# A change to a kernel

A Trainium2 kernel in raw Bass. Each change is traced through the code before it is run; then its result is given, and at the end why.

## The inputs

From the reference program:

~~~python
D_MODEL = 1024
BATCH = 1
SEQ = 1024
DEPTH = 1
N_ATTN_HEADS = 8
HEAD_DIM = 64
ATTN_WIDTH = N_ATTN_HEADS * HEAD_DIM
CONV_GROUPS = 8
CONV_WIDTH = 512
CONV_K = 3
D_FF = 4 * D_MODEL
PLE_DIM = 256
Q_BLOCK = 128
EPS = 1e-6
SPLIT_SIZES = (ATTN_WIDTH, ATTN_WIDTH, ATTN_WIDTH, CONV_WIDTH, CONV_WIDTH, CONV_WIDTH, D_MODEL, D_MODEL)
SPLIT_POINTS = tuple(int(v) for v in np.cumsum(SPLIT_SIZES)[:-1])
D_IN = sum(SPLIT_SIZES)
NSA_HEADS = 8
NSA_KV = 2
NSA_REP = NSA_HEADS // NSA_KV
RWKV_HEADS = 8
NSA_WIDTH = NSA_HEADS * HEAD_DIM
RWKV_WIDTH = RWKV_HEADS * HEAD_DIM
MIX_WIDTH = NSA_WIDTH + RWKV_WIDTH
KV_WIDTH = NSA_KV * HEAD_DIM
ROPE_DIM = HEAD_DIM // 4
ROPE_THETA = 500000.0
CMP_BLOCK = 32
CMP_STRIDE = 16
CMP_HIDDEN = 256
SEL_BLOCK = 64
SEL_TOPK = 8
WINDOW = 512
DECAY_RANK = 64
ICLR_RANK = 64
RWKV_SHIFT_WIDTH = 3 * RWKV_WIDTH + DECAY_RANK + ICLR_RANK
IN_WIDTH = sum(IN_SIZES)
SCALE = HEAD_DIM ** -0.5
RMS_EPS = 1e-6
GN_EPS = 64e-5
NEG_INF = -1e30
def setup_inputs(seed=0):
    out = dict(first_inputs(seed))
    for name, value in second_inputs(seed + 1).items():
        if name != "x":
            out[name + "_2"] = value
    return out
def setup_inputs(seed=0):
    import zlib
    import numpy as np
    out = dict(_drawn_inputs(seed))
    spreads = {}
    factors = {'g_ple': 8.0,
     'cmp_pos_k_2': 8.0,
     'cmp_w1_k_2': 6.308,
     'cmp_w2_k_2': 6.256,
     'cmp_pos_v_2': 8.0,
     'decay_up_2': 8.0,
     'k_k_2': 8.0,
     'k_a_2': 4.018,
     'gn_w_2': 4.798,
     'gn_b_2': 8.0}
    for name, (base, spread) in spreads.items():
        noise = np.random.default_rng([zlib.crc32(name.encode()), seed]).standard_normal(out[name].shape)
        drawn = base * np.exp(spread * noise) if base else spread * noise
        out[name] = __import__('jax').numpy.asarray(drawn.astype(out[name].dtype))
    for name, factor in factors.items():
        out[name] = (out[name] * factor).astype(out[name].dtype)
    return out
~~~

## The kernel

This version passes the check below. Parts that the changes do not touch are left out, as marked.

~~~python
import numpy as np
from contextlib import ExitStack
import concourse.bass as bass
from concourse import mybir
F32 = mybir.dt.float32
F32R = mybir.dt.float32r
ALU = mybir.AluOpType
ACT = mybir.ActivationFunctionType
AX = mybir.AxisListType.X
class Shared:
    def __init__(self, nc=None, io=None, ps=None, sem=None, view=None, data=None, sums=0, gates=0):
        self.nc, self.io, self.ps = nc, io, ps
        self.sem, self.view, self.data = sem, view, data
        self.sums, self.gates = sums, gates
P = 128
S = 1024
D = 1024
KT = D // P
HALF = 512
# ... lines 20 to 25 left out
SLOT = 2048
VG = 256 + 24
RING = 3
# ... lines 29 to 85 left out
ORDER, START = weight_order()
XT_AT = 0
HT_AT = 8192
RING_AT = 16384
CA_AT = RING_AT + RING * SLOT
CP_AT = CA_AT + 1024
DA_AT = CP_AT + 3072
ARENA = 53192
DA = ARENA - DA_AT
HI_AT = DA - 2 * SLOT
# ... lines 96 to 107 left out
class Count:
    def __init__(self, sem):
        self.sem, self.n = sem, 0
    def inc(self, ins):
        ins.then_inc(self.sem, 1)
        self.n += 1
        return self.n
def build(nc, io):
    with ExitStack() as ctx:
        gn_eps = ctx.enter_context(nc.sbuf_tensor("gn_eps", [P, 1], F32))[:, :]
        eps = ctx.enter_context(nc.sbuf_tensor("eps", [P, 1], F32))[:, :]
        base = -(-nc.sbuf_base // 64) * 64
        ps = ctx.enter_context(nc.psum_tensor("ps", [P, 8 * 512], F32))
        def sem(name):
            return ctx.enter_context(nc.semaphore(name))
# ... lines 123 to 134 left out
        def view(at, *shape):
            n = int(np.prod(shape))
            start, tensor = [(start, tensor) for start, end, tensor in areas if start <= at and at + n <= end][0]
            return shaped(tensor[:, at - start:at - start + n], shape)
# ... lines 139 to 143 left out
        def data(at, *shape):
            return view(DA_AT + at, *shape)
        k = Shared(nc=nc, io=io, ps=ps, sem=sem, view=view, data=data)
        k.part, k.data_part = part, lambda at, *shape: part(DA_AT + at, *shape)
        k.bank = lambda b, n=512: ps[:, b * 512:b * 512 + n]
# ... lines 149 to 152 left out
        k.used = {}
# ... lines 154 to 162 left out
        k.piece_used = []
# ... lines 164 to 168 left out
def load_weights(k, sp, last):
    for u in range(k.loaded, min(last, len(ORDER))):
        if u >= RING:
            used, value = k.used[u - RING]
# ... lines 173 to 177 left out
class Tiles:
    def __init__(self, k, name, readers, banks=4):
        self.k, self.readers, self.banks = k, readers, banks
        self.filled = k.sem(f"{name}_filled")
        self.emptied = {r: k.sem(f"{name}_emptied_{r}") for r in ("a", "v") if r in readers}
        self.rank, seen = [], {"a": 0, "v": 0}
        for r in readers:
            seen[r] += 1
            self.rank.append(seen[r])
    def bank(self, n, width=512):
        return self.k.bank(n % self.banks, width)
# ... lines 189 to 191 left out
    def may_read(self, eng, n):
        eng.wait_ge(self.filled, n + 1)
    def read(self, ins, n):
        ins.then_inc(self.emptied[self.readers[n]], 1)
def norm_scratch(k):
    return (view_cp(k, 0), view_cp(k, 512)), view_cp(k, 1024), view_cp(k, 1536), view_cp(k, 2048), view_cp(k, 2560)
# ... lines 198 to 205 stand in the diff
        for n, pieces in enumerate(of_tile):
            for piece in pieces:
                if piece not in index:
                    index[piece] = self.base + len(self.what)
                    self.what.append(piece)
                self.last[index[piece]] = n
            self.of_tile.append([index[piece] for piece in pieces])
        for i in range(len(self.what)):
# ... lines 214 to 220 stand in the diff
    def whole(self, p):
        return self.k.view(self.at(p), SLOT // 2)
    def lo(self, p):
        return self.k.part(self.at(p), SLOT // 2)
    def may_split(self, p, n, limit):
        if p >= self.base + len(self.what) or n == 0 and p - self.base >= limit:
            return False
        if p - self.places >= self.base and self.last[p - self.places] >= n:
            return False
        unit = self.what[p - self.base][0]
        return not (unit >= RING and self.k.used[unit - RING][0] is self.filled and self.k.used[unit - RING][1] > n)
    def split_ahead(self, eng, n, limit=4):
        while self.may_split(self.next, n, limit):
            p = self.next
            if p >= 4:
                eng.wait_ge(*self.k.piece_used[p - self.places])
            block_landed(self.k, eng, self.what[p - self.base][0])
            cast = eng.copy if eng is self.k.nc.scalar else eng.tensor_copy
            cast(self.hi(p), self.whole(p)).then_inc(self.k.hi_ready, 1)
            self.next += 1
    def lower_ahead(self, eng, n):
        end = self.lowered
        while self.may_split(end, n, self.places):
            end += 1
        self.lower(eng, end - self.base)
    def lower(self, g, upto=None):
        end = self.base + (len(self.what) if upto is None else upto)
        first, self.lowered = self.lowered, end
        for p in range(first, end):
            g.wait_ge(self.k.hi_ready, p + 1)
            g.tensor_tensor(self.lo(p), self.whole(p), self.hi(p).bitcast(F32), ALU.subtract).then_inc(self.k.lo_ready, 1)
    def ready(self, pe, n):
        pe.wait_ge(self.k.lo_ready, max(self.of_tile[n]) + 1)
def split_tile(k, v, hi, lo, whole):
    v.wait_ge(k.vec.sem, k.vec.inc(v.tensor_copy(hi, whole)))
    return v.tensor_tensor(lo, whole, hi.bitcast(F32), ALU.subtract)
def three_passes(pe, out, pairs):
    for i, ((ah, al), (bh, bl), wait) in enumerate(pairs):
# ... lines 259 to 278 left out
def input_phase(k):
# ... lines 280 to 284 left out
    sg = (k.data(20480, HALF), view_cp(k, 2560))
# ... lines 286 to 290 left out
    turned = [k.view(XT_AT + 7172, 512)] + [view_cp(k, 1024 + 512 * i) for i in range(3)]
    kept_gates = k.view(HT_AT, 2, 8, HALF)
    branches, yc_lo, o_lo = k.data_part(8192, 8, HALF), k.data_part(4096, 4, S), k.data_part(0, 4, S)
    sq, acc, root, rstd, _ = norm_scratch(k)
# ... lines 295 to 301 left out
    at = {d: n for n, d in enumerate(dense)}
    N = len(dense)
    TAIL = 4
    tiles = Tiles(k, "in", ["v" if s in ("cc", "cb") else "a" for _, s, _ in dense], banks=3)
# ... lines 306 to 314 left out
    pieces = Pieces(k, tiles.filled, [units_of(*d) for d in dense])
    for n, d in enumerate(dense):
        for unit, _ in units_of(*d):
# ... lines 318 to 322 left out
    last = [c == 0 for _, i, c in chunks]
# ... lines 324 to 330 left out
    sem = k.sem
# ... lines 332 to 335 left out
    k.kept = [sem(f"gates_kept{i}") for i in range(2)]
    gate_tiles = [d for d in dense if d[1] in ("ga", "gc") and at[d] < N - 2]
    z_ready, keep_ready, beta_ready, w_ready = sem("z_ready"), sem("keep_ready"), sem("beta_ready"), sem("weight_ready")
    turn_mm, turn_read, av_mm, o_read = sem("weight_turned"), sem("turned_read"), sem("values_done"), sem("o_read")
    conv_done = sem("conv_done")
    k.branch_ready, k.gates_in = sem("branches_split"), [sem(f"gates_in{i}") for i in range(5)]
    def rows(e):
        return slice(64 * e, 64 * e + 64)
# ... lines 344 to 609 left out
                    v.tensor_copy(ident_r, k.const("ident")).then_inc(const_ready, 1)
# ... lines 611 to 634 left out
def stream_phase(k):
# ... lines 636 to 644 left out
    sg = k.view(HT_AT, 2, 8, HALF)
# ... lines 646 to 651 left out
    sq, acc, root, rstd, tmp = norm_scratch(k)
# ... lines 653 to 665 left out
    plan = [(st, h, i, s, m) for st, h in stages for i, (s, m) in enumerate(parts[st])]
    at = {(st, h, s, m): n for n, (st, h, _, s, m) in enumerate(plan)}
# ... lines 668 to 694 left out
    for st, h, i, s, m in plan:
# ... lines 696 to 700 left out
        if (st, h, i) in residual_at:
            half, _, ts = residual_at[st, h, i]
# ... lines 703 to 706 left out
    for st, h, i, _, _ in plan:
        fresh += sum(by_vector for _, _, _, by_vector in squares_at[st, h, i])
        for half, t in gated_at.get((st, h, i), ()):
# ... lines 710 to 712 left out
    tiles = Tiles(k, "st", [reader(s, m) for _, _, _, s, m in plan])
    def unit(st, h, s, m):
        if st == "pp":
            return START["pp"]
        base = START[st, h]
# ... lines 718 to 726 left out
    pieces = Pieces(k, tiles.filled, [split_of(st, h, s, m) for st, h, _, s, m in plan])
    for n, (st, h, _, s, m) in enumerate(plan):
        for one, _ in split_of(st, h, s, m):
# ... lines 730 to 743 left out
    with nc.Block() as block:
# ... lines 745 to 896 left out
        def _(v):
# ... lines 898 to 915 left out
            def low(k_hi, lo, whole_, hi):
                v.wait_ge(k.act.sem, k_hi)
                return v.tensor_tensor(lo, whole_, hi.bitcast(F32), ALU.subtract)
# ... lines 919 to 922 left out
            for n, (st, h, i, s, m) in enumerate(plan):
# ... lines 924 to 940 left out
                if here in residual_at:
                    half, gain, ts = residual_at[here]
# ... lines 943 to 949 left out
                if here in normed_at:
                    half, gain, ts = normed_at[here]
# ... lines 952 to 961 left out
                if s in ("ya", "yc"):
# ... lines 963 to 967 left out
                    if s == "yc":
                        v.wait_ge(tiles.emptied["v"], tiles.rank[n])
                        v.tensor_tensor(mix[:, m], sg[:, 0, m], g, ALU.add).then_inc(mix_sum, 1)
# ... lines 971 to 978 left out
                elif s == "up":
                    low(ff_hi[h, m], ff[:, KT + m % 8], ff_whole[:, KT + m % 8], ff[:, m % 8]).then_inc(ff_ready, 1)
                if st == "mlp" and h == 1 and 61 <= i < 63:
                    low(p_cast[i - 61], p_lo[:, i - 61], p[:, i - 61], p_hi[:, i - 61]).then_inc(h_ready, 1)
                for half, t in gated_at.get(here, ()):
                    g, x = f[:, t], k.xT[:, t, cols(half)]
# ... lines 985 to 990 stand in the diff
    q2, qr = k.data(8192, 4, S), k.data(18688, 4, S)
    kc_vc, kskw = k.data(0, 2, S), k.data(2048, 2, S)
    vsvw, gl = k.data(4096, 2, nt, P), k.data(6144, nt, 3, 8)
    mixn = k.data(12544, 4, S)
# ... lines 995 to 1011 left out
    k.last, stay = k.view(CA_AT + 816, 13), k.view(CA_AT + 832, 13)
# ... lines 1013 to 1018 left out
    def rows(g):
        return slice(64 * g, 64 * g + 64)
# ... lines 1021 to 1030 left out
    N = len(items)
# ... lines 1032 to 1037 left out
        kind, t, _ = items[i]
# ... lines 1039 to 1076 left out
    sem = k.sem
    k.h1_in, k.evicted, first_mm = sem("h1_in"), sem("projection_out"), sem("scores_first")
    k.kept_before = 16 * 15
# ... lines 1080 to 1086 left out
    t_mm, t_copied = sem("turned"), {"a": sem("turned_copied_a"), "v": sem("turned_copied_v")}
# ... lines 1088 to 1092 left out
    woven = IN3_TILES
    W = len(woven)
# ... lines 1095 to 1097 left out
    def unit_of(s, m):
        if s == "gnsa":
            return (START["nsa"] + 3 * (m // 2), m % 2)
        base = START["in3", 0]
        return {"wdad": (base, 0), "k3": (base + 1 + m, 0), "r3": (base + 1 + m, 1),
                "v3": (base + 5 + m // 2, m % 2), "grwkv": (base + 7 + m // 2, m % 2)}[s]
    pieces = Pieces(k, in3.filled, [[unit_of(s, m)] for s, m in woven], places=2)
    for n, (s, m) in enumerate(woven):
# ... lines 1106 to 1111 stand in the diff
    total = KT * (W - BEFORE)
    for x, (i, c) in enumerate(slots):
        while done < total and done * len(slots) < total * (x + 2) and i >= free_at:
# ... lines 1115 to 1123 left out
    with nc.Block() as block:
        @block.sync
        def _(sp):
            for n in range(W):
# ... lines 1128 to 1132 left out
                sp.dma_start(io["raw_keep"][:, n * HALF:(n + 1) * HALF], bounce).then_inc(k.kept[0], 16)
# ... lines 1134 to 1138 left out
        def _(pe):
            pe.wait_ge(k.cp_in, 32)
            ident = k.const("ident")
# ... lines 1142 to 1299 left out
        def _(a):
# ... lines 1301 to 1348 left out
            for i in range(N + 2):
# ... lines 1350 to 1355 left out
                if i < N:
                    copy_turned(i, slice(1 if len(of_item[i]) > 2 else 0, None))
                if i == FIRST - 1:
                    pieces.split_ahead(a, BEFORE)
# ... lines 1360 to 1365 stand in the diff
            v.wait_ge(k.rope_in, 16)
            v.wait_ge(k.spilled, 16)
            def shift_woven(n):
                s, m = woven[n]
                if s in MU_AT:
                    i = MU_AT[s] + m
                    v.wait_ge(k.evicted, len([t for t in woven[:n + 1] if t[0] in MU_AT]))
                    v.tensor_copy(k.last[:, i:i + 1], in3_bank[:, HALF - 1:HALF])
                    ins = v.scalar_tensor_tensor(bounce[:, 1:HALF], in3_bank[:, 0:HALF - 1], k.const("shift_mu_2")[:, i:i + 1],
                                                 bounce[:, 1:HALF], ALU.mult, ALU.add)
                else:
                    in3.may_read(v, n)
                    v.wait_ge(k.kept[0], k.kept_before + 16 * n)
# ... lines 1379 to 1382 left out
            def step(ins):
                v.wait_ge(k.vec.sem, k.vec.inc(ins))
# ... lines 1385 to 1462 left out
            def importance(t):
# ... lines 1464 to 1468 left out
                four = pw.rearrange("p g (b f) -> p g b f", f=4)
# ... lines 1470 to 1525 left out
            def gather(i):
# ... lines 1527 to 1533 left out
                four = lambda x: x.rearrange("p (j c) -> p j c", j=4)
                if kind == "win":
                    v.tensor_tensor(out, four(k.bank(unit_bank[kind, t])), four(bsb[:, u % 2]), ALU.mult).then_inc(o_read, 1)
# ... lines 1537 to 1542 left out
            for i in range(N + 3):
# ... lines 1544 to 1555 left out
                    select(chosen[i])
                if i == FIRST - 1:
                    pieces.lower_ahead(v, BEFORE)
# ... lines 1559 to 1564 stand in the diff
            g_.wait_ge(k.cp_in, 32)
            g_.wait_ge(k.spilled, 16)
            for i, (x, tile, h) in enumerate(swaps):
# ... lines 1568 to 1609 left out
CHUNK = 64
NCHUNK = S // CHUNK
LEVELS = 6
GN_EPS = 64e-5
DECAY = float(np.exp(-0.5))
CD = {}
_at = 0
for _name, _n in (("mask", 128), ("level", LEVELS * CHUNK), ("eye", CHUNK), ("up", 512), ("resets", 1024)):
    CD[_name] = (_at, _n)
# ... lines 1619 to 1621 left out
def gates_phase(k):
    nc, io = k.nc, k.io
    r3, k3, v3 = k.data(0, 4, S), k.data(4096, 4, S), k.data(8192, 4, S)
    mixn, KK, A, wdad = k.data(12544, 4, S), k.data(12544, 4, S), k.data(17664, 4, S), k.data(16640, 1, S)
# ... lines 1626 to 1632 stand in the diff
    plan, tiles = IN3_TILES, k.in3
# ... lines 1634 to 1653 stand in the diff
    def wide(b):
        return k.ps[:, b * 512:b * 512 + S]
    with nc.Block() as block:
        @block.sync
        def _(sp):
            kept = io["raw_keep"].rearrange("p (n c) -> p n c", c=HALF)
            def back(to, s, landed):
                first = plan.index((s, 0))
                step = 2 if s in ("k3", "r3") else 1
                sp.dma_start(to, kept[:, first:first + step * to.shape[1]:step]).then_inc(landed, 16)
            back(raw["gnsa"], "gnsa", gnsa_in)
            back(wdad[:, :, cols(0)], "wdad", wdad_in)
            sp.dma_start(k.view(CP_AT, CD_N), io["consts_d"]).then_inc(k.cp_in, 16)
            back(k3[:, :, cols(0)], "k3", k3_in)
            back(r3[:, :, cols(0)], "r3", raw_in)
            back(v3[:, :, cols(0)], "v3", raw_in)
            back(raw["grwkv"], "grwkv", raw_in)
            load_weights(k, sp, START["in3", 1] + 5)
# ... lines 1672 to 1690 stand in the diff
                s, m = plan[n - N]
                tiles.may_fill(pe, n)
                pieces.ready(pe, n)
                p = pieces.of_tile[n][0]
                pairs = [((pieces.hi(p)[:, t * P:(t + 1) * P], pieces.lo(p)[:, t * P:(t + 1) * P]),
                          (H[:, t], H[:, KT + t]), None) for t in range(KT)]
                three_passes(pe, tiles.bank(n), pairs).then_inc(tiles.filled, 1)
# ... lines 1698 to 1724 left out
            for n in range(N, 2 * N):
# ... lines 1726 to 1735 left out
                if (s, m) == ("v3", 0):
                    kk_norm(3)
                if s == "v3" and m:
# ... lines 1739 to 1744 stand in the diff
            def sigmoid_gate(n):
                s, m = plan[n - N]
                for h in range(2):
# ... lines 1748 to 1750 left out
                    elif m == 0:
                        a.wait_ge(*((gnsa_in, 32) if s == "gnsa" else (raw_in, 48)))
                    x = tiles.bank(n) if h else raw[s][:, m]
                    if s == "gnsa":
                        if g >= 2:
                            a.wait_ge(gated, g - 1)
                        a.activation(sg_nsa[:, h], x, ACT.Sigmoid).then_inc(sg_ready, 1)
                    else:
                        if m:
                            a.wait_ge(tiles.emptied["v"], at["grwkv", m - 1] + 1)
                        elif h == 0:
                            a.wait_ge(a_used, 4)
                        a.activation(sg if h == 0 else raw["gnsa"][:, m], x, ACT.Sigmoid).then_inc(sg_ready, 1)
            def keep_gate(m):
                a.wait_ge(tiles.emptied["v"], at["grwkv", m] + 1)
                for h in range(2):
                    a.dma_start(io["gate_keep"][:, m * S + h * HALF:m * S + (h + 1) * HALF],
                                raw[("grwkv", "gnsa")[h]][:, m]).then_inc(k.kept[h], 16)
            def evict(n):
# ... lines 1770 to 1772 left out
                a.activation(dest[s][:, m, cols(1)], tiles.bank(n), ACT.Identity, scale=stay[:, i:i + 1]).then_inc(k.evicted, 1)
            def square(m):
                a.wait_ge(tiles.emptied["v"], at["k3", m] + 1)
                if m == 0:
                    a.wait_ge(k3_in, 32)
                a.activation(A[:, m], k3[:, m], ACT.Square, scale=kk_[:, m:m + 1]).then_inc(kq_ready, 1)
            def norm_root(m):
                a.wait_ge(kn_mm, m + 1)
                a.activation(A[:, m], wide(4), ACT.Sqrt).then_inc(kn_root, 1)
            def iclr(m):
                a.wait_ge(a_mm, m + 1)
                a.wait_ge(kn_read, m + 1)
                a.activation(A[:, m], wide(6), ACT.Sigmoid, bias=a0[:, m:m + 1]).then_inc(a_ready, 1)
            def decay(m):
                a.wait_ge(w_mm, m + 1)
                a.activation(L[:, m], wide(4 + 2 * (m % 2)), ACT.Sigmoid, bias=w0[:, m:m + 1]).then_inc(w_read, 1)
            for n in range(N, 2 * N):
# ... lines 1790 to 1801 left out
                if s == "wdad":
                    a.wait_ge(tiles.emptied["v"], n + 1)
                    a.wait_ge(wdad_in, 32)
                    a.activation(wdad[0:64], wdad[0:64], ACT.Tanh).then_inc(tanh_done, 1)
# ... lines 1806 to 1812 left out
                if s == "k3" and m:
                    square(m)
                    norm_root(m - 1)
                if (s, m) == ("v3", 0):
# ... lines 1817 to 1822 stand in the diff
            mu, kk_, ka = k.const("shift_mu_2"), k.const("k_k_2"), k.const("k_a_2")
            def step(ins):
                v.wait_ge(k.vec.sem, k.vec.inc(ins))
            def gate(n):
                s, m = plan[n - N]
                for h in range(2):
                    g = 2 * m + h
                    x = sg_nsa[:, h] if s == "gnsa" else sg if h == 0 else raw["gnsa"][:, m]
                    v.wait_ge(sg_ready, g + 1 + (8 if s == "grwkv" else 0))
# ... lines 1832 to 1847 left out
            def normalise(m):
# ... lines 1849 to 1854 left out
                v.scalar_tensor_tensor(KK[:, m], k3[:, m], kk_[:, m:m + 1], root, ALU.mult, ALU.mult).then_inc(kn_read, 1)
            def rate(m):
                v.wait_ge(a_ready, m + 1)
                for h in range(2):
                    step(v.tensor_scalar(tmp[h], A[:, m, cols(h)], ka[:, m:m + 1], no_iclr[:, m:m + 1], ALU.mult, ALU.add))
                    step(v.tensor_tensor(k3[:, m, cols(h)], k3[:, m, cols(h)], tmp[h], ALU.mult))
                v.nop().then_inc(a_used, 1)
            def run(m):
                v.wait_ge(w_read, m + 1)
# ... lines 1864 to 1890 stand in the diff
    L, A, KK = k.view(XT_AT, 4, S), k.data(17664, 4, S), k.data(12544, 4, S)
    low = lambda at, *shape: k.view(HT_AT + at, *shape)
    high = lambda at, *shape: k.view(XT_AT + 4096 + at, *shape)
    gate = (L[:, :, 0:HALF], low(0, 4, HALF))
    mask, level = k.view(CP_AT + CD["mask"][0], P), k.view(CP_AT + CD["level"][0], LEVELS, CHUNK)
    eye = k.view(CP_AT + CD["eye"][0], CHUNK)
    def five(tile):
# ... lines 1898 to 1918 stand in the diff
        "inv_x_mm", "inv_x", "inv_w_mm", "inv_t", "inv_g"))
    x_bank, w_bank, G = (2, 4), (3, 7), (slice(0, 2), slice(2, 4))
    zs_mm, z_ready, u_mm, u_ready, y_mm, y_read, s_mm, s_ready = (
# ... lines 1922 to 1932 left out
    plan = [(h, m) for h in range(2) for m in range(8)]
    tiles = Tiles(k, "out", ["v"] * 16)
    units = [START["wout", h] + m // 2 for h, m in plan]
    pieces = Pieces(k, tiles.filled, [[(unit, m % 2)] for unit, (_, m) in zip(units, plan)])
    for n, unit in enumerate(units):
        k.used[unit] = (tiles.filled, n + 1)
# ... lines 1939 to 1954 left out
    def at(c):
        return slice(c * CHUNK, (c + 1) * CHUNK)
    def four(b, width=CHUNK):
        return k.bank(b, 4 * width).rearrange("p (m c) -> p m c", m=4)
    def half(b, at):
        return k.bank(b)[:, at:at + 2 * CHUNK].rearrange("p (m c) -> p m c", m=2)
    def bc(x, n=4):
        return x.unsqueeze(1).to_broadcast((x.shape[0], n, x.shape[1]))
    with nc.Block() as block:
        @block.sync
# ... lines 1965 to 1970 stand in the diff
                sp.wait_ge(bo_in, 4 * (h + 1))
                sp.dma_start(k3[:, :, cols(h)], part("mix_keep", h)).then_inc(mix_in[h], 16)
            sp.wait_ge(y_mm, C)
            sp.wait_ge(s_ready, C)
            kept = io["x_keep"].rearrange("p (t s) -> p t s", t=KT)
            for (ts, h), (landed, _) in zip(((slice(0, 4), 0), (slice(4, 8), 0), (slice(0, 8), 1)), x_back):
                sp.dma_start(k.xT[:, ts, cols(h)], kept[:, ts, cols(h)]).then_inc(landed, 16)
# ... lines 1978 to 1987 left out
        def _(pe):
            ident = k.const("ident")
# ... lines 1990 to 2012 left out
            def project(n):
# ... lines 2014 to 2022 left out
                three_passes(pe, tiles.bank(n), pairs).then_inc(tiles.filled, 1)
# ... lines 2024 to 2033 left out
            def group_pairs(i, bank, at, lhs, rhs):
                out = k.bank(bank)[:, at:at + 2 * CHUNK].rearrange("p (m c) -> p m c", m=2)
                for m in range(2):
                    for e in range(2):
# ... lines 2038 to 2058 stand in the diff
                    last = pe.transpose(four(1, P)[:, m], vt, ident)
                last.then_inc(turn_mm, 1)
            def value_part(c):
                pe.wait_ge(turn_read, 2 * c + 2)
# ... lines 2063 to 2088 left out
            def solve(c):
# ... lines 2090 to 2096 left out
                pairs(6, lambda m, e: gg[rows(e), c % 2, m], lambda m, e: zz[rows(e), 0, m]).then_inc(u_mm, 1)
# ... lines 2098 to 2108 left out
            def state_product(c):
                pe.wait_ge(z_ready, c + 1)
                if 8 <= c < 12:
                    pe.wait_ge(d_ready, c - 7)
                for m in range(4):
                    for e in range(2):
# ... lines 2115 to 2121 stand in the diff
                if c < C:
                    inv_x(c, 0)
                    turn(c)
# ... lines 2125 to 2157 left out
                    bonus(3 + n)
                if n == 9:
                    total(0)
# ... lines 2161 to 2168 stand in the diff
                    a.wait_ge(done, i - 1)
                a.activation(sq(i), cc(i), ACT.Square).then_inc(q2_ready, 1)
            def inverse_root(i):
                a.wait_ge(var_mm, i + 1)
                a.activation(sq(i), sums_at(1, i // 4), ACT.Ln, bias=k.gn_eps, scale=1.0 / HD).then_inc(ln_done, 1)
                a.wait_ge(ln_done, i + 1)
                a.activation(sq(i), sq(i), ACT.Exp, scale=-0.5).then_inc(root2, 1)
            def split_hi(i):
                t = i % 4
                if i < 4:
                    a.wait_ge(done, 5 + i)
                    a.copy(hi_r[:, t, cols(1)], r3[:, t, cols(1)]).then_inc(mix_hi, 1)
                else:
                    a.wait_ge(mix_in[1], 32)
                    a.copy(hi_n[:, t, cols(1)], k3[:, t, cols(1)]).then_inc(mix_hi, 1)
# ... lines 2184 to 2191 left out
            def out_root(h):
# ... lines 2193 to 2195 left out
                a.activation(root, k.bank(7), ACT.Sqrt, bias=k.eps, scale=1.0 / D).then_inc(root_done, 1)
            def exps(c):
                if c >= 2:
# ... lines 2199 to 2214 stand in the diff
                if c < C:
                    a.wait_ge(turn_mm, 2 * c + 1)
                    if c >= 2:
                        a.wait_ge(y_mm, c - 1)
                    a.copy(bkt[:, c % 2], four(0, P)).then_inc(turn_read, 1)
                    a.wait_ge(turn_mm, 2 * c + 2)
                    a.copy(uv[64:128, c % 2], four(1, P)[64:128]).then_inc(turn_read, 1)
                if c >= 1:
                    a.wait_ge(u_mm, c)
                    for e in range(2):
                        a.copy(uv[0:64, (c - 1) % 2, :, rows(e)], four(6)[rows(e)]).then_inc(u_ready, 1)
                if c < C:
                    for l in range(1, LEVELS):
                        n = (LEVELS - 1) * c + l
                        for i in range(2):
# ... lines 2230 to 2232 left out
                            a.copy(xx[:, l % 2, G[i]], half(x_bank[i], 0)).then_inc(x_ready[i], 1)
                        if l == 3 and c >= 1:
                            a.wait_ge(y_mm, c)
                            a.copy(A[:, :, at(c - 1)], four(6)).then_inc(y_read, 1)
# ... lines 2237 to 2264 left out
        def _(v):
# ... lines 2266 to 2317 left out
            def combine(c):
                v.wait_ge(zs_mm, c + 1)
                v.wait_ge(zv_ready, c + 1)
                if c >= 1:
                    v.wait_ge(u_mm, c)
                v.tensor_tensor(zz[:, 0], four(5), zv[:, c % 2], ALU.add).then_inc(z_ready, 1)
# ... lines 2324 to 2328 left out
                                ALU.mult).then_inc(s_ready, 1)
            def masked(c):
                v.wait_ge(raw_mm, c + 1)
# ... lines 2332 to 2338 stand in the diff
                    combine(c - 1)
                if c < C:
                    v.wait_ge(off_ready, LEVELS * c + 1)
# ... lines 2342 to 2344 left out
                    for i in range(2):
                        v.wait_ge(x_mm[i], LEVELS * c + 1)
                        v.tensor_tensor(tt[:, 0, G[i]], half(x_bank[i], 0), bc(eye, 2), ALU.add).then_inc(t_ready[i], 1)
                    v.wait_ge(zv_mm, c + 1)
                    v.tensor_copy(zv[:, c % 2], four(0)).then_inc(zv_ready, 1)
# ... lines 2350 to 2394 left out
                    scale_out(0)
            take(15)
            scale_out(1)
# ... lines 2398 to 2419 stand in the diff
                n = k.pool.inc(g.tensor_tensor(r3[:, m, here], r3[:, m, here], k3[:, m, here], ALU.mult))
                g.wait_ge(k.pool.sem, n)
                g.tensor_scalar(r3[:, m, here], r3[:, m, here], rk[:, m:m + 1], None, ALU.mult).then_inc(bo_in, 1)
            def add_square(n):
# ... lines 2424 to 2427 left out
                if m == 0:
                    g.tensor_copy(oacc[h], osq[n % 2]).then_inc(acc_ready, 1)
# ... lines 2430 to 2436 stand in the diff
                g.wait_ge(mab_ready, c + 1)
                for l in range(LEVELS):
                    if c >= 2:
                        g.wait_ge(x_mm[1], LEVELS * (c - 1))
                    g.tensor_tensor(off[:, c % 2, l], mab[:, c % 2], bc(level[:, l]), ALU.mult).then_inc(off_ready, 1)
# ... lines 2442 to 2450 left out
def pack(inputs):
# ... lines 2452 to 2457 left out
    def tiles(w, c0, n=256):
# ... lines 2459 to 2487 left out
        blocks["gnsa", j] = tiles(w2["gnsa"], j * 256)
        blocks["grwkv", j] = tiles(w2["grwkv"], j * 256)
        blocks["v3", j] = tiles(w2["v"], j * 256)
# ... lines 2491 to 2501 left out
    blocks["wdad", 0] = tiles(w2["wdad"], 0, 128)
# ... lines 2503 to 2515 left out
        at, n = CA[name]
# ... lines 2517 to 2532 left out
        at, n = CC[name]
# ... lines 2534 to 2549 left out
    for base in (0, 64):
# ... lines 2551 to 2562 left out
    at = CD["level"][0]
# ... lines 2564 to 2567 left out
    cd[:, CD["eye"][0]:CD["eye"][0] + 64] = np.tile(np.eye(64), (2, 1))
# ... lines 2569 to 2573 left out
def kernel(**inputs):
# ... lines 2575 to 2578 left out
    io = {name[3:]: nc.dram_tensor(name, a.shape, F32, kind="ExternalInput").ap() for name, a in arrays.items()}
    for name, n in KEPT.items():
        io[name] = nc.dram_tensor(name, (P, n), F32, kind="Internal").ap()
    io["out"] = nc.dram_tensor("out_T", (D, S), F32, kind="ExternalOutput").ap()
# ... lines 2583 to 2585 left out
~~~

## The check

Each version is built for the chip and then run in the instruction-level simulator with its race detector on. The run must end, and the outputs must be finite and agree with the reference within bounds. A version can fail by a data race, a semaphore race, a deadlock, NaN or inf, wrong values, a read of memory that it has not written, or a refusal by the build. The simulator fills memory that was never written with NaN and refuses most reads of bytes that still belong to an earlier tile. The race detector takes semaphore waits and drains, with what follows from them, as order. Queue order serves between TensorE's matmuls and transposes, except in the row-tile case below; on another engine it does not order a compute instruction's write after an earlier compute instruction's read, whatever the distance. It also counts as data races, when nothing orders them, two engines on one PSUM bank and 32-partition quadrant, reads included; two matmuls from different row tiles of one tiling mode into one bank and quadrant; and two Pool instructions in which different Q7 cores both read or both write the same 16 partitions, the cores being counted from each operand's start partition. A wait on an engine's compute instruction covers its earlier compute instructions. Most reads of SBUF or PSUM bytes last written under another tensor's name are refused, padding included.

## Change 1, to the kernel above

~~~diff
--- before.py
+++ after.py
@@ -198,8 +198,8 @@
 def view_cp(k, at, n=512):
     return k.view(CP_AT + at, n)
 class Pieces:
-    def __init__(self, k, filled, of_tile, places=4):
-        self.k, self.base, self.filled, self.places = k, len(k.piece_used), filled, places
+    def __init__(self, k, filled, of_tile, places=4, turned=0):
+        self.k, self.base, self.filled, self.places, self.turned = k, len(k.piece_used), filled, places, turned
         self.what, self.last = [], {}
         index = {}
         self.of_tile = []
@@ -214,7 +214,7 @@
             k.piece_used.append((filled, self.last[self.base + i] + 1))
         self.next = self.lowered = self.base
     def hi(self, p):
-        return self.k.data_part(HI_AT + (4 - self.places + p % self.places) * (SLOT // 2), SLOT // 2)
+        return self.k.data_part(HI_AT + (4 - self.places + (p + self.turned) % self.places) * (SLOT // 2), SLOT // 2)
     def at(self, p):
         unit, half = self.what[p - self.base]
         return RING_AT + (unit % RING) * SLOT + half * (SLOT // 2)
@@ -985,6 +985,10 @@
                     v.wait_ge(tiles.emptied["a"], tiles.rank[at["gate", half, "gate", t]])
                     step(v.tensor_tensor(g, g, pp_out[half][:, t], ALU.mult))
                     v.tensor_tensor(x, x, g, ALU.add).then_inc(x_new, 1)
+def later_piece(s, m):
+    base = START["in3", 1]
+    return {"gnsa": (base + m // 2, m % 2), "wdad": (base + 2, 0), "k3": (base + 3 + m, 0), "r3": (base + 3 + m, 1),
+            "v3": (base + 7 + m // 2, m % 2), "grwkv": (base + 9 + m // 2, m % 2)}[s]
 def nsa_phase(k):
     nc, io = k.nc, k.io
     nt = S // P
@@ -1106,6 +1110,10 @@
         k.used[unit_of(s, m)[0]] = (in3.filled, n + 1)
     for i, j in enumerate((1, 2, 4, 5)):
         k.used[START["nsa"] + j] = (hid_mm, i + 1)
+    k.later_pieces = Pieces(k, in3.filled, [[] for _ in range(W)] + [[later_piece(s, m)] for s, m in woven], turned=1)
+    for n, (s, m) in enumerate(woven):
+        k.used[later_piece(s, m)[0]] = (in3.filled, W + n + 1)
+    assert k.later_pieces.base % 4 == 1
     BEFORE, FIRST = 4, 3
     slots = [(i, 2 if len(of_item[i]) > 2 else 0) for i in range(FIRST, place["sel", 5, 3])]
     steps, ends_tile, done, free_at = {}, {}, 0, -1
@@ -1360,6 +1368,9 @@
                 for n in ends_tile.get(i, ()):
                     scale_woven(n)
                     pieces.split_ahead(a, n + 1)
+                    if n == W - 1:
+                        a.wait_ge(in3.filled, W)
+                        k.later_pieces.split_ahead(a, 0, limit=2)
         @block.vector
         def _(v):
             v.wait_ge(k.cp_in, 32)
@@ -1559,6 +1570,8 @@
                 for n in ends_tile.get(i, ()):
                     shift_woven(n)
                     pieces.lower_ahead(v, n + 1)
+                    if n == W - 1:
+                        k.later_pieces.lower(v, 2)
         @block.gpsimd
         def _(g_):
             g_.wait_ge(k.rope_in, 16)
@@ -1626,7 +1639,7 @@
     L = k.view(XT_AT, 4, S)
     raw = {"gnsa": k.view(XT_AT + 4096, 4, HALF), "grwkv": k.view(XT_AT + 6144, 4, HALF)}
     sg_nsa = k.data(18688, 2, HALF)
-    sg, tmp = view_cp(k, 2560), (view_cp(k, 2560), k.data(21760, HALF))
+    sg, tmp = k.data(16640, HALF), (view_cp(k, 2560), k.data(21760, HALF))
     up, resets = k.view(CP_AT + CD["up"][0], 512), k.view(CP_AT + CD["resets"][0], S)
     stay, no_iclr = k.view(CA_AT + 832, 13), k.view(CP_AT + 2128, 4)
     H = k.part(HT_AT, 16, HALF)
@@ -1634,20 +1647,16 @@
     N = len(plan)
     at = {p: N + n for n, p in enumerate(plan)}
     dest = {"r3": r3, "k3": k3, "v3": v3, "wdad": wdad}
-    def piece_of(s, m):
-        base = START["in3", 1]
-        return {"gnsa": (base + m // 2, m % 2), "wdad": (base + 2, 0), "k3": (base + 3 + m, 0), "r3": (base + 3 + m, 1),
-                "v3": (base + 7 + m // 2, m % 2), "grwkv": (base + 9 + m // 2, m % 2)}[s]
-    pieces = Pieces(k, tiles.filled, [[] for _ in range(N)] + [[piece_of(s, m)] for s, m in plan])
-    for s, m in plan:
-        k.used[piece_of(s, m)[0]] = (tiles.filled, at[s, m] + 1)
+    pieces = k.later_pieces
     sem = k.sem
     sg_ready, gated = sem("sigmoid_gate_ready"), sem("gate_used")
     tanh_done, w_mm, w_read = sem("tanh_done"), sem("decay_mm"), sem("decay_read")
     kq_ready, kn_mm, kn_root, kn_read = sem("kk_squares"), sem("kk_norm_mm"), sem("kk_norm_root"), sem("kk_norm_read")
     a_mm, a_ready, a_used, k.prep_done = sem("iclr_mm"), sem("iclr_ready"), sem("iclr_used"), sem("prep_done")
     raw_in, gnsa_in, wdad_in, k3_in = sem("raw_in"), k.gates_in[4], k.p_in, k.rope_in
-    kept_before = [k.kept_before + 16 * N, 16 * 15]
+    k.kept_gates = [k.kept_before + 16 * N + 16 * 4, 16 * 15 + 16 * 4]
+    k.exp_ready, k.ops_ready, k.raw_mm = sem("chunk_exp"), sem("chunk_operands"), sem("chunk_raw")
+    chunk = chunk_buffers(k)
     shifted = [p for p in plan if p[0] in MU_AT]
     def cols(h):
         return slice(h * HALF, (h + 1) * HALF)
@@ -1672,19 +1681,14 @@
             sp.wait_ge(gated, 8)
             sp.dma_start(io["mix_keep"], k.data(12544, 4096)).then_inc(k.spilled, 16)
             load_weights(k, sp, START["wout", 0] + RING)
-            for i in range(2):
-                sp.wait_ge(k.kept[i], kept_before[i] + 16 * 4)
             sp.wait_ge(raw_in, 48)
         @block.gpsimd
         def _(g):
             n = k.pool.inc(g.memset(resets, 1.0))
             g.wait_ge(k.pool.sem, n)
             k.resets_ready = k.pool.inc(g.memset(resets.rearrange("p (c t) -> p c t", t=CHUNK)[:, :, 0:1], 0.0))
-            for m in range(4):
-                pieces.lower(g, 17 + m)
-                g.wait_ge(a_used, m + 1)
-                g.tensor_tensor(A[:, m], A[:, m], KK[:, m], ALU.mult).then_inc(k.prep_done, 1)
-            pieces.lower(g)
+            g.wait_ge(k.prep_done, 12)
+            chunk_operands(k, g, chunk, 0)
         @block.tensor
         def _(pe):
             def project(n):
@@ -1739,6 +1743,7 @@
                     iclr(m - 1)
                 if (s, m) == ("grwkv", 0):
                     iclr(3)
+            chunk_raw(k, pe, chunk, 0)
         @block.scalar
         def _(a):
             w0, a0, kk_ = k.const("decay_w0_2"), k.const("iclr_a0_2"), k.const("k_k_2")
@@ -1817,6 +1822,10 @@
                     norm_root(3)
                 if s == "v3" and m:
                     iclr(m - 1)
+                if (s, m) == ("grwkv", 1):
+                    a.wait_ge(k.prep_done, 8)
+                    chunk_exps(k, a, chunk, 0)
+            a.preload_act_table_set("natural_log_exp_and_others")
             keep_gate(3)
         @block.vector
         def _(v):
@@ -1864,27 +1873,74 @@
                 for h in range(2):
                     v.tensor_tensor_scan(L[:, m, cols(h)], resets[:, cols(h)], L[:, m, cols(h)], 0.0, ALU.mult, ALU.add
                                          ).then_inc(k.prep_done, 1)
+            def add_rate(m):
+                v.wait_ge(a_used, m + 1)
+                v.tensor_tensor(A[:, m], A[:, m], KK[:, m], ALU.mult).then_inc(k.prep_done, 1)
             step(v.tensor_scalar(no_iclr, ka, -1.0, 1.0, ALU.mult, ALU.add))
             for n in range(N, 2 * N):
                 s, m = plan[n - N]
-                if (s, m) == ("grwkv", 0):
-                    rate(2)
-                    rate(3)
+                pieces.lower_ahead(v, n)
                 if s in ("gnsa", "grwkv"):
                     gate(n)
                 else:
                     shift(n)
+                if (s, m) == ("k3", 1):
+                    v.wait_ge(k.pool.sem, k.resets_ready)
+                if s == "k3" and m:
+                    run(m - 1)
                 if s == "r3" and m:
                     normalise(m - 1)
+                if (s, m) == ("v3", 0):
+                    run(3)
                 if (s, m) == ("v3", 1):
                     normalise(3)
                 if s == "v3" and m >= 2:
                     rate(m - 2)
-                if (s, m) == ("grwkv", 0):
-                    v.wait_ge(k.pool.sem, k.resets_ready)
-                if s == "grwkv" and m:
-                    run(m - 1)
-            run(3)
+                    add_rate(m - 2)
+                if s == "grwkv" and m < 2:
+                    rate(2 + m)
+                    add_rate(2 + m)
+def chunk_buffers(k):
+    low = lambda at, *shape: k.view(HT_AT + at, *shape)
+    def four_of(tile):
+        return tile.rearrange("p a (c d) -> p a c d", c=4)
+    def early(at, n):
+        return k.view(CP_AT + CD["resets"][0] + at, 4 * n).rearrange("p (c d) -> p c d", c=4)
+    b = Shared()
+    b.L, b.A, b.KK = k.view(XT_AT, 4, S), k.data(17664, 4, S), k.data(12544, 4, S)
+    b.r3, b.k3 = k.data(0, 4, S), k.data(4096, 4, S)
+    b.ra = [x.rearrange("p (c d) -> p c d", c=4) for x in (view_cp(k, 2560), low(0, 4 * P), low(512, 4 * P))]
+    bk, er, ek = four_of(low(1024, 2, 4 * P)), four_of(low(2048, 2, 4 * CHUNK)), four_of(low(2560, 2, 4 * CHUNK))
+    b.bk = lambda c: bk[:, c % 2] if c else early(512, P)
+    b.er = lambda c: er[:, c % 2] if c else early(0, CHUNK)
+    b.ek = lambda c: ek[:, c % 2] if c else early(256, CHUNK)
+    b.last_er, b.er_neg = k.view(CP_AT + 2140, 4, 4), k.data(17408, 4, CHUNK)
+    return b
+def chunk_exps(k, a, b, c):
+    at = slice(c * CHUNK, (c + 1) * CHUNK)
+    a.activation(b.last_er[:, c % 4], b.L[:, :, (c + 1) * CHUNK - 1], ACT.Exp, scale=-DECAY)
+    a.activation(b.er(c), b.L[:, :, at], ACT.Exp, scale=-DECAY)
+    a.activation(b.ek(c), b.L[:, :, at], ACT.Exp, scale=DECAY).then_inc(k.exp_ready, 1)
+def chunk_operands(k, g, b, c):
+    at, o = slice(c * CHUNK, (c + 1) * CHUNK), b.ra[c % 3]
+    g.wait_ge(k.exp_ready, c + 1)
+    g.tensor_tensor(o[:, :, 0:64], b.r3[:, :, at], b.er(c), ALU.mult)
+    g.tensor_scalar(o[:, :, 64:65], b.KK[:, :, c * CHUNK:c * CHUNK + 1], -1.0, None, ALU.mult)
+    n = k.pool.inc(g.tensor_scalar(b.er_neg, b.er(c), -1.0, None, ALU.mult))
+    g.wait_ge(k.pool.sem, n)
+    k.pool.inc(g.tensor_tensor(o[:, :, 65:128], b.KK[:, :, c * CHUNK + 1:(c + 1) * CHUNK], b.er_neg[:, :, 0:63], ALU.mult))
+    o = b.bk(c)
+    g.tensor_tensor(o[:, :, 0:64], b.A[:, :, at], b.ek(c), ALU.mult)
+    g.tensor_tensor(o[:, :, 64:128], b.k3[:, :, at], b.ek(c), ALU.mult).then_inc(k.ops_ready, 1)
+    g.wait_ge(k.pool.sem, k.pool.n)
+def chunk_raw(k, pe, b, c):
+    pe.wait_ge(k.ops_ready, c + 1)
+    for m in range(4):
+        for e in range(2):
+            half = slice(64 * e, 64 * e + 64)
+            last = pe.matmul(k.bank(e if c else 4 + e).rearrange("p (m c) -> p m c", m=4)[:, m], b.bk(c)[half, m],
+                             b.ra[c % 3][half, m], start=True, stop=True)
+    last.then_inc(k.raw_mm, 1)
 def rwkv_phase(k):
     nc, io = k.nc, k.io
     r3, k3, v3 = k.data(0, 4, S), k.data(4096, 4, S), k.data(8192, 4, S)
@@ -1898,21 +1954,19 @@
         return tile.rearrange("p (a b) (c d) -> p a b c d", a=2, c=4)
     def four_of(tile):
         return tile.rearrange("p a (c d) -> p a c d", c=4)
-    ra = [x.rearrange("p (c d) -> p c d", c=4) for x in (low(0, 4 * P), low(512, 4 * P), view_cp(k, 2560))]
-    bk, last_er = four_of(low(1024, 2, 4 * P)), k.view(CP_AT + 2140, 4, 4)
-    er, ek = four_of(low(2048, 2, 4 * CHUNK)), four_of(low(2560, 2, 4 * CHUNK))
+    chunk = chunk_buffers(k)
+    ra, last_er = chunk.ra, chunk.last_er
     mm, mab = five(low(3072, 4, 4 * P)), four_of(low(5120, 2, 4 * CHUNK))
     bkt, uv, zv = four_of(low(5632, 2, 4 * P)), four_of(low(6656, 2, 4 * P)), four_of(low(7680, 2, 4 * CHUNK))
     off, tt = five(high(0, 2 * LEVELS, 4 * CHUNK)), four_of(high(3072, 1, 4 * CHUNK))
     gg, zz = four_of(high(3328, 2, 4 * CHUNK)), four_of(high(3840, 1, 4 * CHUNK))
     xx, st = four_of(k.data(16640, 2, 4 * CHUNK)), four_of(k.data(17152, 1, 4 * CHUNK))
-    er_neg = k.data(17408, 4, CHUNK)
     sem = k.sem
     mt = [(m, h) for m in range(4) for h in range(2)]
     def rows(e):
         return slice(64 * e, 64 * e + 64)
-    exp_ready, ops_ready, raw_mm, mm_ready, mab_ready = (sem("chunk_exp"), sem("chunk_operands"), sem("chunk_raw"),
-                                                         sem("chunk_masked"), sem("chunk_mab"))
+    exp_ready, ops_ready, raw_mm = k.exp_ready, k.ops_ready, k.raw_mm
+    mm_ready, mab_ready = sem("chunk_masked"), sem("chunk_mab")
     off_ready, turn_mm, turn_read, zv_mm, zv_ready = (sem("chunk_levels"), sem("chunk_turned"), sem("chunk_turned_read"),
                                                       sem("chunk_zv_mm"), sem("chunk_zv"))
     x_mm, x_ready, w_mm, t_ready, g_ready = ([sem(f"{name}{i}") for i in range(2)] for name in (
@@ -1965,6 +2019,8 @@
         def _(sp):
             def part(name, h):
                 return io[name].rearrange("p (m s) -> p m s", m=4)[:, :, cols(h)]
+            for i in range(2):
+                sp.wait_ge(k.kept[i], k.kept_gates[i])
             sp.wait_ge(exp_ready, 8)
             sp.dma_start(gate[0], part("gate_keep", 0)).then_inc(gate_in[0], 16)
             for h in range(2):
@@ -2038,21 +2094,15 @@
                         last = pe.matmul(out[rows(e), m], lhs(2 * i + m, e), rhs(2 * i + m, e), start=True, stop=True)
                 return last
             def raw(c):
-                pe.wait_ge(ops_ready, c + 1)
-                if c >= 1:
-                    pe.wait_ge(zv_ready, c)
-                    pe.wait_ge(turn_read, 2 * c)
-                for m in range(4):
-                    for e in range(2):
-                        last = pe.matmul(four(e, P)[:, m], bk[rows(e), c % 2, m], ra[c % 3][rows(e), m], start=True,
-                                         stop=True)
-                last.then_inc(raw_mm, 1)
+                pe.wait_ge(zv_ready, c)
+                pe.wait_ge(turn_read, 2 * c)
+                chunk_raw(k, pe, chunk, c)
             def turn(c):
                 pe.wait_ge(mm_ready, 2 * c + 2)
                 if 10 <= c < 14:
                     pe.wait_ge(ln_done, c - 9)
                 for m in range(4):
-                    last = pe.transpose(four(0, P)[:, m], bk[:, c % 2, m], ident)
+                    last = pe.transpose(four(0, P)[:, m], chunk.bk(c)[:, m], ident)
                 last.then_inc(turn_mm, 1)
                 for m in range(4):
                     vt = k.data(8192 + m * S + c * CHUNK - CHUNK, P)
@@ -2115,7 +2165,6 @@
                         last = pe.matmul(four(5)[rows(e), m], bkt[:, c % 2, m, rows(e)], uv[:, c % 2, m, rows(e)],
                                          start=True, stop=True)
                 last.then_inc(s_mm, 1)
-            raw(0)
             for c in range(C + 1):
                 if c >= 1:
                     state_part(c - 1)
@@ -2161,8 +2210,6 @@
             total(1)
         @block.scalar
         def _(a):
-            a.wait_ge(k.prep_done, 12)
-            a.preload_act_table_set("natural_log_exp_and_others")
             def square(i):
                 a.wait_ge(d_ready, i + 1)
                 if i >= 2:
@@ -2199,16 +2246,13 @@
                     a.wait_ge(ops_ready, c - 1)
                 if c >= 4:
                     a.wait_ge(s_ready, c - 3)
-                a.activation(last_er[:, c % 4], L[:, :, (c + 1) * CHUNK - 1], ACT.Exp, scale=-DECAY)
-                a.activation(er[:, c % 2], L[:, :, at(c)], ACT.Exp, scale=-DECAY)
-                a.activation(ek[:, c % 2], L[:, :, at(c)], ACT.Exp, scale=DECAY).then_inc(exp_ready, 1)
+                chunk_exps(k, a, chunk, c)
             def both_heads(c):
                 a.wait_ge(mm_ready, 2 * c + 2)
                 if c >= 2:
                     a.wait_ge(off_ready, LEVELS * (c - 1))
                 a.copy(mab[0:64, c % 2], mm[0:64, c % 2, 0, :, 64:128])
                 a.copy(mab[64:128, c % 2], mm[0:64, c % 2, 1, :, 64:128]).then_inc(mab_ready, 1)
-            exps(0)
             exps(1)
             both_heads(0)
             for c in range(C + 1):
@@ -2332,7 +2376,7 @@
                 if c >= 2:
                     v.wait_ge(y_mm, c - 1)
                 for e in range(2):
-                    v.tensor_tensor(mm[:, c % 2, e], four(e, P), bc(mask), ALU.mult).then_inc(mm_ready, 1)
+                    v.tensor_tensor(mm[:, c % 2, e], four(e if c else 4 + e, P), bc(mask), ALU.mult).then_inc(mm_ready, 1)
             masked(0)
             for c in range(C + 1):
                 if c >= 1:
@@ -2398,22 +2442,11 @@
         @block.gpsimd
         def _(g):
             def operands(c):
-                g.wait_ge(exp_ready, c + 1)
                 if c >= 3:
                     g.wait_ge(y_mm, c - 2)
                 if c >= 2:
                     g.wait_ge(turn_read, 2 * c - 3)
-                o = ra[c % 3]
-                g.tensor_tensor(o[:, :, 0:64], r3[:, :, at(c)], er[:, c % 2], ALU.mult)
-                g.tensor_scalar(o[:, :, 64:65], KK[:, :, c * CHUNK:c * CHUNK + 1], -1.0, None, ALU.mult)
-                n = k.pool.inc(g.tensor_scalar(er_neg, er[:, c % 2], -1.0, None, ALU.mult))
-                g.wait_ge(k.pool.sem, n)
-                k.pool.inc(g.tensor_tensor(o[:, :, 65:128], KK[:, :, c * CHUNK + 1:(c + 1) * CHUNK],
-                                           er_neg[:, :, 0:63], ALU.mult))
-                o = bk[:, c % 2]
-                g.tensor_tensor(o[:, :, 0:64], A[:, :, at(c)], ek[:, c % 2], ALU.mult)
-                g.tensor_tensor(o[:, :, 64:128], k3[:, :, at(c)], ek[:, c % 2], ALU.mult).then_inc(ops_ready, 1)
-                g.wait_ge(k.pool.sem, k.pool.n)
+                chunk_operands(k, g, chunk, c)
             rk = k.const("r_k_2")
             def bonus_in(i):
                 m, here = i % 4, cols(i // 4)
@@ -2430,7 +2463,8 @@
                 else:
                     g.wait_ge(acc_ready, sums_before(n))
                     g.tensor_tensor(oacc[h], oacc[h], osq[n % 2], ALU.add).then_inc(acc_ready, 1)
-            operands(0)
+            for i in range(2):
+                g.wait_ge(k.kept[i], k.kept_gates[i])
             for c in range(C):
                 if 8 <= c < 12:
                     bonus_in(c - 8)
~~~

### Trace

1. The hunks in order:
 - `Pieces` gains `turned`, which shifts the slot that `hi(p)` returns.
 - `later_piece(s, m)` moves out of the gates phase.
 - `nsa_phase` builds `k.later_pieces` on `in3.filled` and records `k.used` for its units.
 - The nsa ScalarE loop calls `k.later_pieces.split_ahead(a, 0, limit=2)` after the last woven tile. The VectorE loop calls `k.later_pieces.lower(v, 2)` there.
 - `gates_phase`: `sg` moves to data 16640, the pieces are the shared ones, and the chunk semaphores and `k.kept_gates` are made here.
 - The gates sync block loses two `kept` waits.
 - The gates Pool block loses the lowering and the `A*KK` products, and gains `chunk_operands(0)`.
 - PE gains `chunk_raw(0)` into banks 4 and 5.
 - ScalarE gains `chunk_exps(0)` and the table preload.
 - VectorE gains `lower_ahead`, `add_rate` and an earlier `run`.
 - The chunk helpers are new.
 - `rwkv_phase` uses the helpers, drops its chunk 0 work and takes the `kept` waits on sync and Pool.

2. Slots of `hi`. The nsa pieces have `places=2`, so `4 - 2 + p % 2` gives slots 2 and 3. The later pieces have `places=4, turned=1`, and the assert fixes `base % 4 == 1`. The first piece therefore takes (1+1)%4 = 2, the second 3, the third 0. The two early pieces land only in the slots that the woven pieces already hold. `a.wait_ge(in3.filled, W)` precedes the call, so the woven matmuls that read those slots are done. The addresses close.

3. Registration. `of_tile` has W empty lists and then W single-piece lists, so `self.last` for the first later piece is W and `piece_used` gets `(in3.filled, W + 1)`. `k.used[later_piece(s, m)[0]]` is `(in3.filled, W + n + 1)`. These agree with the tile numbers N to 2N-1 that the gates loop uses. Closed.

4. Does `split_ahead(a, 0, limit=2)` really split two pieces? Its loop is `while self.may_split(self.next, n, limit)`, with next = base and n = 0.
 - First test: `n == 0 and p - self.base >= limit` is 0 >= 2, false, so it goes on.
 - Second test: `p - self.places >= self.base` is base-4 >= base, false, so it goes on.
 - Third test: `not (unit >= RING and self.k.used[unit - RING][0] is self.filled and self.k.used[unit - RING][1] > n)`.
 The unit is `later_piece` of the first plan tile.

5. What is `k.used[unit - RING]`? The printed uses place the in3,1 units after the woven ones, and `unit_of` gives the in3,0 group offsets 0 to 8: wdad 0, k3/r3 1 to 4, v3 5 and 6, grwkv 7 and 8. With RING = 3 and the in3,1 group directly behind, `START["in3", 1] - 3` is in3,0 offset 6, which holds v3 m = 2 and 3. `weight_order` is left out. Were the six nsa units the ones directly in front, the index would be `START["nsa"] + 3`, which is gnsa m = 2 and 3 and also woven. Either unit was recorded by `k.used[unit_of(s, m)[0]] = (in3.filled, n + 1)`, whose value is at least 1.

6. Is the semaphore the same object? `k.later_pieces = Pieces(k, in3.filled, ...)` stores `in3.filled` in `self.filled`, and the record holds `in3.filled`. So `is` is true. The count n+1 > 0 is true because the argument n is 0. The whole expression is `not True`, so `may_split` returns False at once. The wait on `in3.filled` just above does not enter this test. ScalarE splits no piece and `hi_ready` gets no increment from the call.

7. Why did the earlier form not meet this? There the pieces of the gates phase also had `tiles.filled` of `k.in3`, but their tiles start at N. A call with n of N or more makes every woven count, at most W = N, not greater than n. The new call site alone passes 0.

8. What does VectorE do? `lower(v, 2)` does not consult `may_split`. It sets end = base + 2, then for p = base issues `g.wait_ge(self.k.hi_ready, p + 1)`, a wait for base + 1. Each printed increment of `hi_ready` is one per split piece, in `split_ahead`, and `base` is `len(k.piece_used)`, the number of pieces of all earlier groups. After the last woven piece the count is base. The wait needs one more.

9. Can anything later supply it? The next split of later pieces by ScalarE would be in the gates block. To get there ScalarE must finish `for i in range(N + 2)` of nsa. VectorE sits in its own nsa loop at the item with n == W-1. The woven slots end before `place["sel", 5, 3]`, so attention items remain. VectorE still owes `gather(i)` with its `o_read`, and its share of the turned copies. PE's and ScalarE's remaining waits are mostly in lines left out. But an attention pipeline whose output gathers and share of the turned copies come from VectorE cannot run to the end without them, so ScalarE should stop inside nsa. Even if it came through, the outcome would hang on whether a `Block` end joins the engines, which is not shown.

10. Could the simulator report something before this point? Up to the last woven tile the run differs only by Python-side records, with `turned=0` for all other groups. The `k.used` entries for in3,1 are now made before the nsa sync block loads weights, and `load_weights` reads only `k.used[u - RING]`. No new access occurs earlier. Closed.

11. Gates, briefly. `prep_done` is now raised by VectorE alone: scans 1 to 8 by `run(0)` to `run(3)`, then `add_rate` 9 to 12. ScalarE's wait for 8 means all scans of L, and Pool's wait for 12 covers A and k3, each `add_rate` coming after its `rate`. One engine increments it, so there is no mixed count.

12. `early(...)` for chunk 0 lies over the resets area, whose last reader is the scan in `run(3)`. `chunk_exps(0)` is behind `prep_done` 8, so the overwrite is ordered. bk starts at 512 with 512 columns, er at 0 and ek at 256, within 1024. Closed.

13. `chunk_raw(0)` writes banks 4 and 5, which `norm_root` and `decay` read through `wide(4)`. PE waits for `ops_ready` 1, which follows `exp_ready` and `prep_done` 12; those stand behind the `w_read` and `kn_root` reads. `masked(0)` reads `4 + e`, matching. Closed.

14. The `gate_keep` writes are now awaited in `rwkv_phase` by sync before it reads them back and by Pool before chunk 1 writes the low area. `k.kept_gates` adds 16*4 to each old base, the same total as the removed waits. The remaining buffer risk is small beside step 6.

15. Weighing: the certain event is the empty split followed by an unconditional `hi_ready` wait. It follows from `used[...][1] > n` with n = 0 and does not depend on timing. VectorE is expected to wait for ever in the nsa phase, with PE and ScalarE stalling behind it. The forecast is a deadlock before any of the gates or rwkv changes runs.

Verdict before the run: it deadlocks (chance of passing: 5 in 100).

### Result

The version deadlocked.

~~~text
DeadlockException: Deadlock detected!
simulate(): machine quiescent with 42 timeline(s) still parked — deadlock:
  core 0 I-16503: parked on SemWait { wait: SyncWait { sync_type: semaphore, id: 184, ant_name: Some("turned_copied_v"), wait_mode: sem_ge_imm, wait_value: Some(56), wait_reg: None }, receive_overhead_ns: 29 }
  core 0 I-17563: parked on SemWait { wait: SyncWait { sync_type: semaphore, id: 180, ant_name: Some("scores_read"), wait_mode: sem_ge_imm, wait_value: Some(119), wait_reg: None }, receive_overhead_ns: 8 }
[cut]
~~~

## Trying a fix

Steps 4 to 8 found it: argument 0 splits nothing, so `lower` stalls VectorE. The likely results are the parked waits for `turned_copied_v` 56 and `scores_read` 119; the message is cut. Passing W admits the pieces, and `limit` must then hold at W, keeping slots 0 and 1 untouched.

~~~diff
--- before.py
+++ after.py
@@ -224,5 +224,5 @@
         return self.k.part(self.at(p), SLOT // 2)
     def may_split(self, p, n, limit):
-        if p >= self.base + len(self.what) or n == 0 and p - self.base >= limit:
+        if p >= self.base + len(self.what) or not any(self.of_tile[:n]) and p - self.base >= limit:
             return False
         if p - self.places >= self.base and self.last[p - self.places] >= n:
@@ -1371,5 +1371,5 @@
                     if n == W - 1:
                         a.wait_ge(in3.filled, W)
-                        k.later_pieces.split_ahead(a, 0, limit=2)
+                        k.later_pieces.split_ahead(a, W, limit=2)
         @block.vector
         def _(v):
@@ -1765,5 +1765,5 @@
                             a.wait_ge(tiles.emptied["v"], at["grwkv", m - 1] + 1)
                         elif h == 0:
-                            a.wait_ge(a_used, 4)
+                            a.wait_ge(a_mm, 4)
                         a.activation(sg if h == 0 else raw["gnsa"][:, m], x, ACT.Sigmoid).then_inc(sg_ready, 1)
             def keep_gate(m):
~~~

Two splits now match `lower(v, 2)`. A hidden cycle is mended too: `sigmoid_gate` waited for `a_used` 4 before grwkv 0, while `rate(3)` now follows `gate` of grwkv 1. `a_mm` 4 covers the matmul reads of `wdad` beneath the moved `sg`. Left-out weight loads, the order of the decays, and scratch over `resets` or the rotated `ra` buffers remain risks. Chance of passing: 66 in 100.

The patched version passed the check.

The run confirms that two splits supply what `lower(v, 2)` awaits; the patched version was not run on a chip. The patch cures the first fault and gives up no part of the change. The cycle through `a_used` stands in the printed code, but no run tested either hunk alone. That `a_mm` 4 covers the decay products' reads of `wdad` rests partly on left-out lines.

## Why change 1 failed

The deciding rule is the code's: a wait needs its increment, and `lower` waits without asking `may_split`. Before the change Pool lowered these pieces in the gates block.

The second cycle falls under the same rule: a wait must not expect work that stands behind its own result. Earlier, `rate(3)` preceded `gate(n)` of grwkv 0.

A chip would hang too: the Trainium skill's hang page lists unsatisfiable semaphore waits.

The trace in hindsight. The forecast was right: a deadlock in the nsa phase; the message names no root, but the patched version, which passed, fits the forecast cause. Steps 6 and 8 decided it. Step 5 rested on the unprinted `weight_order`, and step 9 partly on left-out waits; the result shows a parked wait on `turned_copied_v`, a semaphore of the nsa phase.

Step 11 is false in "`add_rate` 9 to 12" and in Pool's wait for 12 being met: `prep_done` would stop at 10, since `add_rate(2)` stands behind `gate(n)` of grwkv 0 and ScalarE's `a_used` wait for 4. That printed second deadlock was missed, so steps 12 and 13 closed on a chunk 0 that would not run. Step 14 names the low area, but the `gate_keep` copies read `raw` from `XT_AT + 4096` up, which `rwkv_phase` reuses as `high` (`off`, `tt`, `gg`). No step tested the moved `sg`, which now lies over `wdad`. Step 7's "alone passes 0" is unproven for calls left out.

To carry over. When a guarded producer loop is called early with a new index, evaluate its guard there and count its increments against the consumer's unguarded waits. When work moves behind another step on one engine, recheck every wait elsewhere that still expects the old order.
